# A change to a kernel

A Trainium2 kernel in raw Bass. Each change is traced through the code before it is run; then its result is given, and at the end why.

## The inputs

From the reference program:

~~~python
D_MODEL = 1024
BATCH = 1
SEQ = 1024
DEPTH = 2
GRID_W = 64
CTX_LEN = 256
HEAD_DIM = 64
ROPE_THETA = 10000.0
NORM_EPS = 1e-6
Q_BLOCK = 128
A_HEADS = 4
A_KV_HEADS = 2
B_HEADS = 4
B_QK_DIM = 32
B_V_DIM = 2 * B_QK_DIM
C_HEADS = 8
C_HEAD = 64
C_WIDTH = C_HEADS * C_HEAD
C_DECAY_LORA = 64
C_ICL_LORA = 64
C_GATE_LORA = 128
N_DIR = 2
C_GN_EPS = 64e-5
A_Q = A_HEADS * HEAD_DIM
A_KV = A_KV_HEADS * HEAD_DIM
B_Q = B_HEADS * 2 * B_QK_DIM
B_V = B_HEADS * B_V_DIM
C_SLICE = 3 * C_WIDTH + N_DIR * C_DECAY_LORA + N_DIR * C_ICL_LORA + C_GATE_LORA
IN_SPLITS = (A_Q, A_Q + A_KV, A_Q + 2 * A_KV, A_Q + 2 * A_KV + B_Q, A_Q + 2 * A_KV + 2 * B_Q, A_Q + 2 * A_KV + 2 * B_Q + B_V)
IN_WIDTH = A_Q + 2 * A_KV + 2 * B_Q + B_V + C_SLICE
MIX_WIDTH = A_HEADS * HEAD_DIM + B_HEADS * B_V_DIM + C_WIDTH
N_GROUPS = 4
EXPERTS_PER_GROUP = 8
N_EXPERTS = N_GROUPS * EXPERTS_PER_GROUP
TOP_K = 2
EXPERT_FF = 512
EXPERT_BLOCK = 128
~~~

The reference program's inputs, by name, type and shape:

~~~text
x: float32 [1, 1024, 1024]
c: float32 [1, 1024]
ctx: float32 [1, 256, 1024]
c_ctx: float32 [1024]
w_mod: float32 [2, 1024, 6144]
b_mod: float32 [2, 6144]
g_mix: float32 [2, 1024]
g_ffn: float32 [2, 1024]
w_in: float32 [2, 1024, 3200]
a_q_gain: float32 [2, 64]
a_k_gain: float32 [2, 64]
b_lq1: float32 [2, 32]
b_lk1: float32 [2, 32]
b_lq2: float32 [2, 32]
b_lk2: float32 [2, 32]
b_subln: float32 [2, 64]
c_mu: float32 [2, 1920]
c_w0: float32 [2, 2, 512]
c_w2: float32 [2, 2, 64, 512]
c_a0: float32 [2, 2, 512]
c_a2: float32 [2, 2, 64, 512]
c_g2: float32 [2, 128, 512]
c_k_k: float32 [2, 512]
c_k_a: float32 [2, 512]
c_r_k: float32 [2, 8, 64]
c_ln_w: float32 [2, 512]
c_ln_b: float32 [2, 512]
w_out: float32 [2, 1024, 1024]
r_w_group: float32 [2, 1024, 4]
r_b_group: float32 [2, 4]
r_w_expert: float32 [2, 1024, 32]
r_b_expert: float32 [2, 32]
e_w1: float32 [2, 32, 1024, 512]
e_w3: float32 [2, 32, 1024, 512]
e_w2: float32 [2, 32, 512, 1024]
g_final: float32 [1024]
~~~

## The kernel

This version passes the check below. Parts that the changes do not touch are left out, as marked.

~~~python
from contextlib import ExitStack, contextmanager
import numpy as np
import concourse.bass as bass
from concourse import mybir
F32 = mybir.dt.float32
I32 = mybir.dt.int32
U32 = mybir.dt.uint32
ALU = mybir.AluOpType
ACT = mybir.ActivationFunctionType
AX = mybir.AxisListType
ds = bass.ds
P = 128
D = 1024
DT = D // P
DEPTH = 2
SEQ = 1024
CTX = 256
TOK = SEQ + CTX
NT = TOK // P
CT = CTX // P
# ... lines 21 to 23 left out
HD = 64
A_Q, A_KV, B_Q, B_V = 256, 128, 256, 256
ATT = A_Q + 2 * A_KV + 2 * B_Q + B_V
CW = 512
CH = 8
# ... lines 29 to 32 left out
NG, EPG, NE, FF = 4, 8, 32, 512
# ... lines 34 to 36 left out
C = 64
NC_CTX = CTX // C
NC_LAT = SEQ // C
NZ = 2
ST = NZ * CH
PAD_ROWS = TOK + 3
SEGMENTS = {"ctx": (0, CT, 1), "lat": (CTX, LT, CTX + 2)}
def tokens_of(seg):
    return SEGMENTS[seg]
@contextmanager
def phase(nc):
    sems = []
    with ExitStack() as ctx:
        def sb(name, shape, dt=F32):
            return ctx.enter_context(nc.sbuf_tensor(nc_name(name), shape, dt))
# ... lines 52 to 76 left out
    cb, sb = table(32)
# ... lines 78 to 81 left out
    before = [i[:, None] < i[None, :], i[:, None] > i[None, :]]
# ... lines 83 to 114 left out
def modulation_phase(nc, net, ps):
    NW = 512
    NCH = 6 * D // NW
    ins = net.ins
    with phase(nc) as (sb, sem):
# ... lines 120 to 123 left out
        bias = [sb(f"bias{b}", [2, NW]) for b in range(2)]
# ... lines 125 to 128 left out
        w_used, sums, added, stored, zeroed, side = (sem(n) for n in
                                                     ("w_used", "sums", "added", "stored", "zeroed", "side"))
        with nc.Block() as block:
# ... lines 132 to 149 left out
            def _(act_e):
# ... lines 151 to 158 left out
                for layer in range(DEPTH):
                    with act_e.Fori(0, NCH // 2) as i:
                        for b in range(2):
                            n = (i * 2 + b)
                            act_e.wait_ge(added, n + (1 + layer * NCH))
                            act_e.dma_start(net.mod[layer][:, ds(n * NW, NW)], res[b][:]).then_inc(stored, 16)
                            act_e.wait_ge(stored, (n + (3 + layer * NCH)) * 16)
            @block.vector
            def _(dve):
# ... lines 168 to 170 left out
                for layer in range(DEPTH):
                    with dve.Fori(0, NCH // 2) as i:
                        for b in range(2):
                            n = (i * 2 + b)
                            dve.wait_ge(sums, n + (1 + layer * NCH))
                            dve.wait_ge(stored, (n + (1 + layer * NCH)) * 16)
                            dve.tensor_tensor(res[b][:], ps[0:2, b, :], bias[b][:], ALU.add).then_inc(added, 1)
            @block.tensor
            def _(pe):
                pe.wait_ge(act_done, 1)
                for layer in range(DEPTH):
                    with pe.Fori(0, NCH // 2) as i:
                        for b in range(2):
# ... lines 184 to 190 left out
                            mm.then_inc(sums, 1)
# ... lines 192 to 195 left out
def input_projection_phase(nc, net, ps, layer):
    ins = net.ins
    with phase(nc) as (sb, sem):
        w = sb("w", [P, DT, IN_W])
        ident = sb("ident", [P, P])
        gain = sb("gain", [P, D])
        G = sb("G", [P, 2, D])
        S = sb("S", [P, 2, D])
# ... lines 204 to 207 left out
        minus_half = sb("minus_half", [P, 1])
# ... lines 209 to 215 left out
        with nc.Block() as block:
            @block.sync
            def _(sp):
                sp.dma_start(ident[:], ins["k_ident"]).then_inc(c_in, 16)
# ... lines 220 to 225 left out
                for seg in ("ctx", "lat"):
                    r0, n, _ = tokens_of(seg)
                    with sp.Fori(0, n) as i:
                        sp.wait_ge(x_used, i + (1 + FIRST[seg]))
                        sp.dma_start(x[:], rows(net.x, i * P + r0)).then_inc(x_in, 16)
            @block.gpsimd
            def _(pool):
                pool.memset(minus_half[:], -0.5).then_inc(const_set, 1)
                pool.memset(zero[:], 0.0).then_inc(const_set, 1)
                pool.wait_ge(const_set, 2)
                if layer == 0:
                    pool.dma_start(net.ye[NE * P:].rearrange("(b p) n -> p b n", p=P),
                                   zero[:].unsqueeze(1).broadcast_to([P, OVER, D])).then_inc(ye_clear, 16)
                    pool.wait_ge(ye_clear, 16)
                for seg in ("ctx", "lat"):
                    with pool.Fori(0, tokens_of(seg)[1]) as i:
                        pool.wait_ge(mean_done, i + (1 + FIRST[seg]))
                        pool.tensor_tensor(small[:, 3:4], small[:, 1:2], minus_half[:], ALU.pow).then_inc(root_done, 1)
            @block.scalar
            def _(act):
# ... lines 246 to 249 left out
                for seg in ("ctx", "lat"):
                    _, n, pr = tokens_of(seg)
                    with act.Fori(0, n) as i:
# ... lines 253 to 255 left out
                        act.activation(hT[:, 4:8, :], ps[:, 1, :].rearrange("p (t n) -> p t n", n=P),
                                       ACT.Copy).then_inc(hT_done, 1)
                        act.wait_ge(stored, k * 16)
                        for c, (c0, cn) in enumerate(NCK):
                            act.wait_ge(prod, (k - 1) * len(NCK) + (c + 2))
                            act.activation(po[:, c0:c0 + cn], ps[:, 2 + c % 6, 0:cn], ACT.Copy).then_inc(out_done, 1)
# ... lines 262 to 265 left out
            def _(dve):
# ... lines 267 to 271 left out
                for seg in ("ctx", "lat"):
                    _, n, _ = tokens_of(seg)
                    j = 1 if seg == "ctx" else 0
                    with dve.Fori(0, n) as i:
# ... lines 276 to 278 left out
                        dve.scalar_tensor_tensor(h[:], x[:], 1.0, x[:], ALU.mult, ALU.mult, accum_out=small[:, 0:1])
# ... lines 280 to 292 left out
            def _(pe):
                pe.sem_inc(prod, 1)
                pe.wait_ge(c_in, 16 * 6)
                for seg in ("ctx", "lat"):
                    _, n, _ = tokens_of(seg)
                    with pe.Fori(0, n) as i:
                        k = i + (1 + FIRST[seg])
                        pe.wait_ge(h_done, k)
                        for t in range(DT):
                            tr = pe.transpose(ps[:, t // 4, (t % 4) * P:(t % 4 + 1) * P],
                                              h[:, t * P:(t + 1) * P], ident[:])
                            if t % 4 == 3:
                                tr.then_inc(hT_ps, 1)
                        pe.wait_ge(hT_done, k * 2)
                        pe.wait_ge(w_in, 16 * DT)
                        for c, (c0, cn) in enumerate(NCK):
# ... lines 309 to 313 left out
QK_W = A_Q + A_KV + 2 * B_Q
QB = QK_W // P
MAPS = 12
HEADS = 8
ORDER = [m for j in range(4) for m in (j, 4 + 2 * j, 5 + 2 * j)]
PLACE = [ORDER.index(m) for m in range(MAPS)]
HEAD_ORDER = [0, 4, 1, 5, 2, 6, 3, 7]
TURN = [HEAD_ORDER.index(h) for h in range(HEADS)]
def map_operands(m):
    return m, 2 if m < 4 else 5 + (m - 4) // 4
def attention_phase(nc, net, ps, layer):
    ins = net.ins
    lam_init = 0.8 - 0.6 * float(np.exp(-0.3 * layer))
    parts = [("ctx", CT)] * (layer < DEPTH - 1) + [("lat", NT)]
    tiles_before = {"ctx": 0, "lat": CT if layer < DEPTH - 1 else 0}
    n_tiles = tiles_before["lat"] + LT
    chunks_before = {"ctx": 0, "lat": tiles_before["lat"] * HEADS}
    with phase(nc) as (sb, sem):
        ident = sb("ident", [P, P])
        QKT = sb("QKT", [P, QB, TOK])
        V = sb("V", [P, NT, A_KV + B_V])
        gains = sb("gains", [P, 6, HD])
        sub_gain = sb("sub_gain", [P, 4, HD])
        lam_in = sb("lam_in", [P, 4, 32])
        lam_pr = sb("lam_pr", [P, 2, 32])
        lam_s = sb("lam_s", [P, 4])
        neg_lam = sb("neg_lam", [P, 1])
        qk = sb("qk", [P, QK_W])
        rope = sb("rope", [P, 2, ROPE_W])
# ... lines 343 to 361 stand in the diff
        qs_clear, pool_step = sem("qs_clear"), sem("pool_step")
        qs_done, scores, max_done, exp_done, comb_done = (
            sem(n) for n in ("qs_done", "scores", "max_done", "exp_done", "comb_done"))
        chunk_ps, pT_done, pv_done, o_used = sem("chunk_ps"), sem("pT_done"), sem("pv_done"), sem("o_used")
        y_mean, y_root, y_done, stored = sem("y_mean"), sem("y_root"), sem("y_done"), sem("stored")
        SCORE = [ps[:, 3 * s:3 * s + 3, :].rearrange("p b n -> p (b n)") for s in range(2)]
# ... lines 368 to 373 stand in the diff
                sp.dma_start(ident[:], ins["k_ident"]).then_inc(c_in, 16)
                for g, (src, n) in enumerate((("a_q_gain", 4), ("a_k_gain", 2))):
                    for h in range(n):
                        sp.dma_start(gains[:, 4 * g + h, :], ins[src][layer].partition_broadcast(P)
                                     ).then_inc(c_in, 16)
                for j, src in enumerate(("b_lq1", "b_lq2", "b_lk1", "b_lk2")):
                    sp.dma_start(lam_in[:, j, :], ins[src][layer].partition_broadcast(P)).then_inc(c_in, 16)
# ... lines 381 to 384 left out
                for seg in ("ctx", "lat"):
                    _, n, pr = tokens_of(seg)
                    with sp.Fori(0, n) as i:
# ... lines 388 to 392 left out
                        sp.dma_start(rope[:], table[ds(i * P, P), :, :]).then_inc(qk_in, 16)
                sp.sem_inc(stored, 16)
                for seg, _ in parts:
                    r0, n, _ = tokens_of(seg)
                    with sp.Fori(0, n) as i:
                        k = i + (1 + tiles_before[seg])
                        sp.wait_ge(y_done, k)
                        sp.dma_start(rows(net.y, i * P + r0)[:, 0:512], yo[:]).then_inc(stored, 16)
                sp.wait_ge(stored, (n_tiles + 1) * 16)
            @block.gpsimd
            def _(pool):
                for seg in ("ctx", "lat"):
                    _, n, pr = tokens_of(seg)
                    src = net.p[pr:pr + n * P, :].rearrange("(t p) n -> p t n", p=P)
# ... lines 407 to 431 stand in the diff
                act.activation(lam_s[:, 2:4], lam_s[:, 0:2], ACT.Exp).then_inc(lam_exp, 1)
                for seg in ("ctx", "lat"):
                    with act.Fori(0, tokens_of(seg)[1]) as i:
                        k = i + (1 + FIRST[seg])
                        act.wait_ge(mean_done, k)
                        act.activation(small[:, 2, :], small[:, 1, :], ACT.Sqrt).then_inc(root_done, 1)
                        act.wait_ge(qkr_ps, k * 2)
                        act.activation(QKT[:, 4:7, ds(i * P + FIRST[seg] * P, P)],
                                       ps[:, 1, 0:3 * P].rearrange("p (t n) -> p t n", n=P),
                                       ACT.Copy).then_inc(qkt_done, 1)
                act.sem_inc(pT_done, 1)
                for seg, kt in parts:
# ... lines 444 to 487 stand in the diff
                dve.wait_ge(c_in, 16 * 15)
                dve.tensor_tensor(lam_pr[:], lam_in[:, 0:2, :], lam_in[:, 2:4, :], ALU.mult)
                dve.drain()
                dve.tensor_reduce(lam_s[:, 0:2], lam_pr[:], AX.X, ALU.add).then_inc(lam_ready, 1)
                dve.tensor_scalar(sub_gain[:], sub_gain[:], 1.0 - lam_init, None, ALU.mult)
                dve.wait_ge(lam_exp, 1)
                dve.scalar_tensor_tensor(neg_lam[:], lam_s[:, 3:4], -lam_init, lam_s[:, 2:3],
                                         ALU.add, ALU.subtract)
                for seg in ("ctx", "lat"):
                    with dve.Fori(0, tokens_of(seg)[1]) as i:
                        k = i + (1 + FIRST[seg])
                        A, B = slice(0, 384), slice(384, QK_W)
                        dve.wait_ge(qk_in, k * 48)
                        dve.tensor_tensor(turned[:, A], qk[:, A], qk[:, A], ALU.mult)
                        dve.drain()
                        dve.tensor_reduce(small[:, 0, :], turned[:, A].rearrange("p (h d) -> p h d", d=HD),
                                          AX.X, ALU.add)
                        dve.drain()
                        dve.tensor_scalar(small[:, 1, :], small[:, 0, :], 1.0 / HD, EPS, ALU.mult, ALU.add
                                          ).then_inc(mean_done, 1)
                        dve.wait_ge(root_done, k)
                        dve.reciprocal(small[:, 3, :], small[:, 2, :])
                        dve.drain()
                        heads = qk[:, A].rearrange("p (h d) -> p h d", d=HD)
                        dve.tensor_tensor(heads, heads, small[:, 3, :].unsqueeze(2).broadcast_to([P, 6, HD]), ALU.mult)
# ... lines 513 to 515 left out
                        if seg == "lat":
                            for cols, q in ((A, 16), (B, 8)):
                                x4 = qk[:, cols].rearrange("p (b j q) -> p b j q", j=2, q=q)
                                t4 = turned[:, cols].rearrange("p (b j q) -> p b j q", j=2, q=q)
# ... lines 520 to 525 left out
                            dve.tensor_tensor(qk[:], qk[:], turned[:], ALU.add)
# ... lines 527 to 530 left out
                        dve.wait_ge(qkr_done, k * 2)
                        dve.sem_inc(qk_used, 1)
                        dve.wait_ge(qkr_ps, k * 2)
                        dve.tensor_copy(QKT[:, 0:4, ds(i * P + FIRST[seg] * P, P)],
                                        ps[:, 0, :].rearrange("p (t n) -> p t n", n=P)).then_inc(qkt_done, 1)
                dve.sem_inc(o_used, 1)
                for seg, kt in parts:
# ... lines 538 to 573 stand in the diff
                        dve.drain()
                        yb = yo[:, 256:512]
                        dve.tensor_tensor(ysq[:], yb, yb, ALU.mult)
                        dve.drain()
                        dve.tensor_reduce(yst[:, 0, :], ysq[:].rearrange("p (h d) -> p h d", d=HD), AX.X, ALU.add)
# ... lines 579 to 591 stand in the diff
                pe.sem_inc(qkt_done, 2)
                for seg in ("ctx", "lat"):
                    with pe.Fori(0, tokens_of(seg)[1]) as i:
                        k = i + (1 + FIRST[seg])
                        pe.wait_ge(qkr_done, k * 2)
                        pe.wait_ge(qkt_done, k * 2)
                        for t in range(QB):
                            tr = pe.transpose(ps[:, t // 4, (t % 4) * P:(t % 4 + 1) * P],
                                              qkr[:, t * P:(t + 1) * P], ident[:])
                            if t in (3, QB - 1):
                                tr.then_inc(qkr_ps, 1)
                pe.sem_inc(scores, 1)
                pe.sem_inc(chunk_ps, 1)
                pe.sem_inc(exp_done, 2)
                pe.sem_inc(pv_done, 2)
                pe.wait_ge(v_in, 64)
                pe.wait_ge(qkt_done, 2 * NT + 2)
                for seg, kt in parts:
# ... lines 610 to 662 stand in the diff
    return ap.rearrange("p (h d) -> p h d", d=HD)
def rwkv_input_phase(nc, net, ps, layer):
    ins = net.ins
    QW = CS // 4
    NCON = 9
    with phase(nc) as (sb, sem):
        ident = sb("ident", [P, P])
        shift, around = sb("shift", [P, P]), sb("around", [P, P])
        minus_half = sb("minus_half", [P, CH])
# ... lines 672 to 690 left out
        kka_done, kd_done, kd_sum_done, rks_done, bonus_done, outs_stored, c_first, halo_set, pool_step = (
            sem(n) for n in ("kka_done", "kd_done", "kd_sum_done", "rks_done", "bonus_done", "outs_stored",
                              "c_first", "halo_set", "pool_step"))
# ... lines 694 to 696 left out
        R, K, V = (lambda par, c=c: pfs[:, par, c * CW:(c + 1) * CW] for c in range(3))
        def steps(eng, step):
# ... lines 699 to 702 left out
            with eng.Fori(0, (NT - 2) // 2) as q:
# ... lines 704 to 707 left out
        with nc.Block() as block:
            @block.sync
            def _(sp):
                sp.dma_start(shift[:], ins["k_shift"]).then_inc(c_first, 16)
                sp.dma_start(around[:], ins["k_around"]).then_inc(c_first, 16)
                sp.dma_start(ident[:], ins["k_ident"]).then_inc(c_first, 16)
# ... lines 714 to 737 left out
            def _(pool):
                pool.memset(halo[:], 0.0).then_inc(halo_set, 1)
                pool.memset(minus_half[:], -0.5).then_inc(half_set, 1)
                pool.wait_ge(half_set, 1)
                pool.wait_ge(c_in, 16 * NCON)
                def step(i, has, par, nth):
# ... lines 744 to 749 left out
                    pool.sem_inc(pool_step, 1)
                    pool.tensor_tensor(kka[:], K(par(0)), ka_g[:], ALU.mult).then_inc(kka_done, 1)
                    pool.wait_ge(ss_done, k)
                    pool.sem_inc(pool_step, 1)
                    pool.tensor_tensor(st[:, 2, :], st[:, 1, :], minus_half[:], ALU.pow).then_inc(root_done, 1)
                    pool.wait_ge(root_done, k)
                    pool.tensor_tensor(rr[:], R(par(0)), rk_g[:], ALU.mult).then_inc(kka_done, 1)
# ... lines 757 to 763 left out
            def _(act):
# ... lines 765 to 768 left out
                def step(i, has, par, nth):
# ... lines 770 to 773 left out
                    if has(-1):
                        act.wait_ge(bonus_done, k - 1)
                        act.wait_ge(g_done, k - 1)
                        act.dma_start(rows(net.gb, (i - 1) * P), gbs[:, par(-1)].rearrange("p j c -> p (j c)")
                                      ).then_inc(gb_stored[par(-1)], 16)
                    if has(1):
                        act.wait_ge(pf_done, k + 1)
                        o = rows(net.scan, (i + 1) * P)
                        act.dma_start(o[:, SCAN_R:SCAN_R + CW], R(par(1))).then_inc(rv_stored[par(1)], 16)
                        act.dma_start(o[:, SCAN_V:SCAN_V + CW], V(par(1))).then_inc(rv_stored[par(1)], 16)
                        act.wait_ge(lt_ps, k + 1)
                        act.activation(lt[:, 0, :], ps[:, 4, 0:P], ACT.Tanh).then_inc(lt_done, 1)
                        act.activation(lt[:, 1, :], ps[:, 4, P:2 * P], ACT.Copy).then_inc(lt_done, 1)
                        act.activation(lt[:, 2, :], ps[:, 4, 2 * P:3 * P], ACT.Sigmoid).then_inc(lt_done, 1)
                    if has(0):
                        act.wait_ge(outs_stored, k * 64)
                        act.wait_ge(sig_done, k)
                        act.activation(l_out[:], pre[:, 0:2, :], ACT.Copy, scale=-DECAY).then_inc(l_done, 1)
                    if has(1):
                        act.wait_ge(g_ps, k + 1)
                        act.wait_ge(gb_stored[par(1)], (nth(1) + 1) * 16)
                        act.activation(gbs[:, par(1), 0, :], ps[:, 5, :], ACT.Copy).then_inc(g_done, 1)
# ... lines 796 to 810 left out
            def _(dve):
                dve.wait_ge(c_in, 16 * NCON)
                def step(i, has, par, nth):
# ... lines 814 to 822 left out
                    if has(-1):
# ... lines 824 to 826 left out
                        dve.wait_ge(gb_stored[par(-1)], (nth(-1) + 1) * 16)
# ... lines 828 to 867 left out
            def _(pe):
                pe.wait_ge(c_first, 16 * 3)
                def step(i, has, par, nth):
# ... lines 871 to 883 left out
                    for t in range(3):
                        tr = pe.transpose(ps[:, 4, t * P:(t + 1) * P],
# ... lines 886 to 898 left out
def scan_phase(nc, net, ps, layer):
    ins = net.ins
    PAIR = 2
    GR = PAIR * NZ
    TOP = LEVELS - 1
    with phase(nc) as (sb, sem):
        ident = sb("ident", [P, P])
# ... lines 906 to 909 left out
        ra, kb = sb("ra", [P, PAIR, NZ, CW]), sb("kb", [P, PAIR, NZ, CW])
# ... lines 911 to 917 left out
        at = sb("at", [P, 2, GR, CH, C])
        T, TT, YI = (sb(n, [P, GR, CH, C]) for n in ("T", "TT", "YI"))
        X = sb("X", [P, NZ, CH, C])
        state = sb("state", [C, 2, NZ, CH, C])
        yo = sb("yo", [C, PAIR, ST, C])
        hi = slice(C, P)
        pe_step, pool_step = sem("pe_step"), sem("pool_step")
# ... lines 925 to 928 left out
        turned, rac_done, kbc_done, g_ps, g_done, at_done, tt0_done = (
            sem(n) for n in ("turned", "rac_done", "kbc_done", "g_ps", "g_done", "at_done", "tt0_done"))
# ... lines 931 to 941 left out
        with nc.Block() as block:
# ... lines 943 to 1080 left out
            def _(pe):
# ... lines 1082 to 1084 left out
                for seg, n, r0, before in segs:
                    with pe.Fori(0, n // PAIR) as i:
# ... lines 1087 to 1103 left out
                        for j in range(PAIR):
                            for half, src in enumerate((rat, kbt)):
# ... lines 1106 to 1113 left out
                                for s in range(ST):
                                    tr = pe.transpose(ps[0:C, 4 * half + s // 4, (s % 4) * P:(s % 4 + 1) * P],
# ... lines 1116 to 1187 left out
def mix_output_phase(nc, net, ps, layer):
    ins = net.ins
    last = layer == DEPTH - 1
# ... lines 1191 to 1194 left out
    with phase(nc) as (sb, sem):
        ident = sb("ident", [P, P])
# ... lines 1197 to 1202 left out
        GA, G, S = sb("GA", [P, 2, D]), sb("G", [P, 2, D]), sb("S", [P, 2, D])
# ... lines 1204 to 1211 left out
        minus_half = sb("minus_half", [P, CH])
# ... lines 1213 to 1222 left out
        diff_done, exp_done, y_mid, y_aff, prod_used, lg_used, pool_step, half_set = (
# ... lines 1224 to 1235 left out
        with nc.Block() as block:
# ... lines 1237 to 1421 left out
            def _(pe):
                pe.wait_ge(c_in, 16 * NCON)
                def step(i, tile):
# ... lines 1425 to 1434 left out
                    if tile(-1):
                        pe.wait_ge(f_done, k - 1)
                        for t in range(DT):
                            tr = pe.transpose(ps[:, 4 + t // 4, (t % 4) * P:(t % 4 + 1) * P],
                                              f[:, t * P:(t + 1) * P], ident[:])
                        tr.then_inc(f_ps, 1)
                    if tile(1):
                        pe.wait_ge(y_done, k + 1)
                        for t in range(DT):
                            tr = pe.transpose(ps[:, t // 4, (t % 4) * P:(t % 4 + 1) * P], y[:, t * P:(t + 1) * P],
# ... lines 1445 to 1454 left out
def placement_phase(nc, net, ps, layer):
    ins = net.ins
    t0 = CT if layer == DEPTH - 1 else 0
    n = NT - t0
    with phase(nc) as (sb, sem):
        ident, before, ones = sb("ident", [P, P]), sb("before", [P, P]), sb("ones", [P, P])
# ... lines 1461 to 1463 left out
        both = sb("both", [P, NT, NE])
# ... lines 1465 to 1563 left out
def expert_phase(nc, net, ps, layer):
    ins = net.ins
    HF = FF // P
    with phase(nc) as (sb, sem):
        ident = sb("ident", [P, P])
# ... lines 1569 to 1577 left out
        yo = [sb(f"yo{b}", [P, D]) for b in range(2)]
        c_in, pool_step, act_step = sem("c_in"), sem("pool_step"), sem("act_step")
# ... lines 1580 to 1587 left out
        XB = lambda b: 6 * b
# ... lines 1589 to 1595 left out
        with nc.Block() as block:
# ... lines 1597 to 1680 left out
            def _(pe):
                pe.wait_ge(c_in, 16)
                pe.sem_inc(y_done, 2)
                def pair(i, before):
                    m = i + (1 + before // 2)
                    for b in range(2):
                        pe.wait_ge(x_in[b], m * 16)
                        for t in range(DT):
                            tr = pe.transpose(ps[:, XB(b) + t // 4, (t % 4) * P:(t % 4 + 1) * P],
# ... lines 1690 to 1701 left out
                    for b in range(2):
                        q = i * 2 + (b + before + 1)
                        pe.wait_ge(h_done, q)
                        for t in range(HF):
                            tr = pe.transpose(ps[:, 6 + b, t * P:(t + 1) * P], h[b][:, t:FF:HF], ident[:])
# ... lines 1707 to 1715 left out
def combine_phase(nc, net, ps, layer):
    ins = net.ins
    last = layer == DEPTH - 1
    segs = [("lat", 0)] if last else [("ctx", 0), ("lat", CT)]
    n_all = LT if last else NT
    with phase(nc) as (sb, sem):
# ... lines 1722 to 1728 left out
        c_in, x_in, used, idx_done, y_in, mean_done, root_done, o_done, stored, pool_step = (
            sem(n) for n in ("c_in", "x_in", "used", "idx_done", "y_in", "mean_done", "root_done", "o_done",
                             "stored", "pool_step"))
        with nc.Block() as block:
            @block.sync
            def _(sp):
# ... lines 1735 to 1738 left out
                for seg, before in segs:
                    r0, n, _ = tokens_of(seg)
# ... lines 1741 to 1744 left out
            def _(pool):
                for seg, before in segs:
                    r0, n, _ = tokens_of(seg)
# ... lines 1748 to 1755 left out
            def _(act):
                act.sem_inc(stored, 16)
                for seg, before in segs:
                    r0, n, _ = tokens_of(seg)
# ... lines 1760 to 1830 left out
    with (nc.psum_tensor("ps", [P, 8, 512], F32) as ps_t, nc.sbuf_tensor("chosen", [P, NT, 2, NE], F32) as chosen,
          nc.sbuf_tensor("gate", [P, NT, 2], F32) as gate, nc.sbuf_tensor("row", [P, NT, 2], U32) as row,
          nc.sbuf_tensor("blocks", [1, OVER + 1], I32) as blocks):
        ps = ps_t[:]
# ... lines 1835 to 1855 left out
~~~

## The check

Each version is built for the chip and then run in the instruction-level simulator with its race detector on. The run must end, and the outputs must be finite and agree with the reference within bounds. A version can fail by a data race, a semaphore race, a deadlock, NaN or inf, wrong values, a read of memory that it has not written, or a refusal by the build. The simulator fills memory that was never written with NaN and refuses most reads of bytes that still belong to an earlier tile. The race detector takes semaphore waits and drains, with what follows from them, as order. Queue order serves between TensorE's matmuls and transposes, except in the row-tile case below; on another engine it does not order a compute instruction's write after an earlier compute instruction's read, whatever the distance. It also counts as data races, when nothing orders them, two engines on one PSUM bank and 32-partition quadrant, reads included; two matmuls from different row tiles of one tiling mode into one bank and quadrant; and two Pool instructions in which different Q7 cores both read or both write the same 16 partitions, the cores being counted from each operand's start partition. A wait on an engine's compute instruction covers its earlier compute instructions. Most reads of SBUF or PSUM bytes last written under another tensor's name are refused, padding included.

## Change 1, to the kernel above

~~~diff
--- before.py
+++ after.py
@@ -343,19 +343,20 @@
         turned = sb("turned", [P, QK_W])
         qkr = sb("qkr", [P, QK_W])
         small = sb("small", [P, 4, 6])
-        qs = sb("qs", [P, MAPS, P])
+        qs = [sb(f"qs{n}", [P, MAPS, P]) for n in range(2)]
         p_a, p_b1 = sb("p_a", [P, TOK]), sb("p_b1", [P, TOK])
         p_b0 = [sb(f"p_b0_{n}", [P, TOK]) for n in range(2)]
         weights = lambda h: p_a if h < 4 else p_b0[h % 2]
         pT = [sb(f"pT{s}", [P, TOK]) for s in range(2)]
         mx = sb("mx", [P, MAPS])
         nm = sb("nm", [P, MAPS])
-        sums = sb("sums", [P, MAPS])
+        sums = sb("sums", [P, 2, MAPS])
         cs = sb("cs", [P, 3, 4])
         rs = sb("rs", [P, HEADS])
         yo = sb("yo", [P, HEADS * HD])
         ysq = sb("ysq", [P, 4 * HD])
-        yst = sb("yst", [P, 4, 4])
+        yst = sb("yst", [P, 3, 4])
+        minus_half = sb("minus_half", [P, 6])
         c_in, v_in, lam_ready, lam_exp = sem("c_in"), sem("v_in"), sem("lam_ready"), sem("lam_exp")
         qk_in, qk_used, mean_done, root_done, qkr_done, qkr_ps, qkt_done = (
             sem(n) for n in ("qk_in", "qk_used", "mean_done", "root_done", "qkr_done", "qkr_ps", "qkt_done"))
@@ -368,6 +369,14 @@
         def turn_chunks(kt):
             return [(t, min(4, kt - t)) for t in range(0, kt, 4)]
         O = ps[:, 7, :]
+        def tiles(eng, n, tile):
+            tile(0, 0, True, False)
+            if n == 2:
+                return tile(1, 1, False, True)
+            with eng.Fori(0, (n - 2) // 2) as q:
+                for o in (1, 2):
+                    tile(q * 2 + o, o % 2, False, False)
+            tile(n - 1, 1, False, True)
         with nc.Block() as block:
             @block.sync
             def _(sp):
@@ -407,25 +416,50 @@
                     t0 = FIRST[seg]
                     pool.dma_start(V[:, t0:t0 + n, 0:A_KV], src[:, :, 384:512]).then_inc(v_in, 16)
                     pool.dma_start(V[:, t0:t0 + n, A_KV:], src[:, :, 1024:1280]).then_inc(v_in, 16)
-                pool.memset(qs[:], 0.0).then_inc(qs_clear, 1)
-                pool.wait_ge(qs_clear, 1)
+                for q in qs:
+                    pool.memset(q[:], 0.0).then_inc(qs_clear, 1)
+                pool.memset(minus_half[:], -0.5).then_inc(qs_clear, 1)
+                pool.wait_ge(qs_clear, 3)
                 pool.wait_ge(qkt_done, 2 * NT + 2)
                 for seg, kt in parts:
                     r0, n, _ = tokens_of(seg)
-                    with pool.Fori(0, n) as i:
+                    def queries(i, par):
                         k = i + (1 + tiles_before[seg])
-                        pool.wait_ge(scores, (k - 1) * MAPS + 1)
+                        if not isinstance(i, int) or i >= 2:
+                            pool.wait_ge(scores, (k - 2) * MAPS + 1)
+                        else:
+                            pool.wait_ge(scores, tiles_before[seg] * MAPS + 1)
+                        if not isinstance(k, int) or k > 1:
+                            pool.wait_ge(qs_done, (k - 1) * 6)
                         pool.sem_inc(pool_step, 1)
                         for kv in range(2):
                             r = slice(64 * kv, 64 * kv + 64)
-                            pool.tensor_copy(qs[r, 2 * kv:2 * kv + 2, :], QKT[r, 0:2, ds(i * P + r0, P)]
+                            pool.tensor_copy(qs[par][r, 2 * kv:2 * kv + 2, :], QKT[r, 0:2, ds(i * P + r0, P)]
                                              ).then_inc(qs_done, 1)
                         pool.wait_ge(qs_done, (k - 1) * 6 + 2)
                         pool.sem_inc(pool_step, 1)
-                        for n in range(4):
-                            r = slice(32 * n, 32 * n + 32)
-                            pool.tensor_copy(qs[r, 4 + n:MAPS:4, :], QKT[r, 3:5, ds(i * P + r0, P)]
+                        for b in range(4):
+                            r = slice(32 * b, 32 * b + 32)
+                            pool.tensor_copy(qs[par][r, 4 + b:MAPS:4, :], QKT[r, 3:5, ds(i * P + r0, P)]
                                              ).then_inc(qs_done, 1)
+                    def root(k):
+                        pool.wait_ge(y_mean, k)
+                        pool.sem_inc(pool_step, 1)
+                        pool.tensor_tensor(yst[:, 2, :], yst[:, 1, :], minus_half[:, 0:4], ALU.pow).then_inc(y_root, 1)
+                    def tile(i, par, first, last):
+                        k = i + (1 + tiles_before[seg])
+                        if first:
+                            queries(i, par)
+                        else:
+                            pool.wait_ge(qs_done, k * 6)
+                            root(k - 1)
+                            pool.wait_ge(y_root, k - 1)
+                        if last:
+                            root(k)
+                            pool.wait_ge(y_root, k)
+                        else:
+                            queries(i + 1, 1 - par)
+                    tiles(pool, n, tile)
             @block.scalar
             def _(act):
                 act.wait_ge(lam_ready, 1)
@@ -444,44 +478,48 @@
                     nk = kt * P
                     chunks = turn_chunks(kt)
                     per_tile, k0, base = HEADS * len(chunks), tiles_before[seg], chunks_before[seg]
-                    with act.Fori(0, tokens_of(seg)[1]) as i:
+                    def exp(k, m, par, first):
+                        act.wait_ge(max_done, (k - 1) * MAPS + (PLACE[m] + 1))
+                        if m % 2 == 0 or m < 4:
+                            if m in (0, 4):
+                                turned = 0 if first else (TURN[3] if m == 0 else TURN[6]) + 1 - HEADS
+                            elif m < 4:
+                                turned = TURN[m - 1] + 1
+                            else:
+                                turned = TURN[2 + m // 2 - 2] + 1 if m >= 8 else 0
+                            act.wait_ge(chunk_ps, (k - k0 - 1) * per_tile + (base + turned * len(chunks) + 1))
+                            dst = p_a if m < 4 else p_b0[(m // 2) % 2]
+                        else:
+                            act.wait_ge(comb_done, (k - 1) * 4 + ((m - 5) // 2 + 1))
+                            dst = p_b1
+                        scale = (HD if m < 4 else 32) ** -0.5
+                        act.activation(dst[:, 0:nk], SCORE[PLACE[m] % 2][:, 0:nk], ACT.Exp, bias=nm[:, m:m + 1],
+                                       scale=scale, accum_out=sums[:, par, m:m + 1]).then_inc(exp_done, 1)
+                    def take(k, h):
+                        act.wait_ge(pv_done, (k - 1) * HEADS + (TURN[h] + 1))
+                        for c, (t, n) in enumerate(chunks):
+                            at = TURN[h] * len(chunks) + c
+                            act.wait_ge(chunk_ps, (k - k0 - 1) * per_tile + (base + at + 2))
+                            act.activation(pT[h // 4][:, t * P:(t + n) * P], ps[:, 6, 0:n * P],
+                                           ACT.Copy).then_inc(pT_done, 1)
+                    def tile(i, par, first, last):
                         k = i + (1 + tiles_before[seg])
-                        def exp(m):
-                            act.wait_ge(max_done, (k - 1) * MAPS + (PLACE[m] + 1))
-                            if m < 4:
-                                turned = TURN[m - 1] + 1 if m else 0
-                                act.wait_ge(chunk_ps, base + (k - k0 - 1) * per_tile + (turned * len(chunks) + 1))
-                                dst = p_a
-                            elif m % 2 == 0:
-                                turned = TURN[2 + m // 2 - 2] + 1 if m >= 8 else 0
-                                act.wait_ge(chunk_ps, base + (k - k0 - 1) * per_tile + (turned * len(chunks) + 1))
-                                dst = p_b0[(m // 2) % 2]
-                            else:
-                                act.wait_ge(comb_done, (k - 1) * 4 + ((m - 5) // 2 + 1))
-                                dst = p_b1
-                            scale = (HD if m < 4 else 32) ** -0.5
-                            act.activation(dst[:, 0:nk], SCORE[PLACE[m] % 2][:, 0:nk], ACT.Exp, bias=nm[:, m:m + 1],
-                                           scale=scale, accum_out=sums[:, m:m + 1]).then_inc(exp_done, 1)
-                        def take(h):
-                            act.wait_ge(pv_done, (k - 1) * HEADS + (TURN[h] + 1))
-                            for c, (t, n) in enumerate(chunks):
-                                at = TURN[h] * len(chunks) + c
-                                act.wait_ge(chunk_ps, base + (k - k0 - 1) * per_tile + (at + 2))
-                                act.activation(pT[h // 4][:, t * P:(t + n) * P], ps[:, 6, 0:n * P],
-                                               ACT.Copy).then_inc(pT_done, 1)
+                        if first:
+                            exp(k, 0, par, first)
+                            exp(k, 4, par, first)
                         for j in range(4):
-                            if j == 0:
-                                exp(0)
-                            exp(4 + 2 * j)
                             if j > 0:
-                                take(3 + j)
-                            exp(5 + 2 * j)
-                            take(j)
+                                exp(k, 4 + 2 * j, par, first)
+                                take(k, 3 + j)
+                            exp(k, 5 + 2 * j, par, first)
+                            take(k, j)
                             if j < 3:
-                                exp(j + 1)
-                        take(7)
-                        act.wait_ge(y_mean, k)
-                        act.activation(yst[:, 2, :], yst[:, 1, :], ACT.Sqrt).then_inc(y_root, 1)
+                                exp(k, j + 1, par, first)
+                        if not last:
+                            exp(k + 1, 0, 1 - par, False)
+                            exp(k + 1, 4, 1 - par, False)
+                        take(k, 7)
+                    tiles(act, tokens_of(seg)[1], tile)
             @block.vector
             def _(dve):
                 dve.sem_inc(comb_done, 1)
@@ -538,36 +576,29 @@
                     nk = kt * P
                     chunks = turn_chunks(kt)
                     per_tile, k0, base = HEADS * len(chunks), tiles_before[seg], chunks_before[seg]
-                    with dve.Fori(0, tokens_of(seg)[1]) as i:
-                        k = i + (1 + tiles_before[seg])
-                        def find_max(m):
-                            scale = (HD if m < 4 else 32) ** -0.5
-                            dve.wait_ge(scores, (k - 1) * MAPS + (PLACE[m] + 1) + 1)
-                            dve.tensor_reduce(mx[:, m:m + 1], SCORE[PLACE[m] % 2][:, 0:nk], AX.X, ALU.max)
-                            dve.drain()
-                            dve.tensor_scalar(nm[:, m:m + 1], mx[:, m:m + 1], -scale, None, ALU.mult
-                                              ).then_inc(max_done, 1)
-                        def combine(j):
-                            m = 4 + 2 * j
-                            dve.wait_ge(exp_done, (k - 1) * MAPS + (PLACE[m + 1] + 3))
-                            dve.reciprocal(cs[:, 0, j:j + 1], sums[:, m + 1:m + 2])
-                            dve.drain()
-                            dve.scalar_tensor_tensor(cs[:, 2, j:j + 1], cs[:, 0, j:j + 1], sums[:, m:m + 1],
-                                                     neg_lam[:], ALU.mult, ALU.mult)
-                            dve.drain()
-                            dve.scalar_tensor_tensor(p_b0[j % 2][:, 0:nk], p_b1[:, 0:nk], cs[:, 2, j:j + 1],
-                                                     p_b0[j % 2][:, 0:nk], ALU.mult, ALU.add).then_inc(comb_done, 1)
-                        for j in range(4):
-                            find_max(j) if j == 0 else None
-                            find_max(4 + 2 * j)
-                            find_max(5 + 2 * j)
-                            find_max(j + 1) if j < 3 else None
-                            combine(j)
-                        dve.reciprocal(rs[:, 0:4], sums[:, 0:4])
-                        dve.reciprocal(rs[:, 4:8], sums[:, 4:12:2])
+                    def find_max(k, m):
+                        scale = (HD if m < 4 else 32) ** -0.5
+                        dve.wait_ge(scores, (k - 1) * MAPS + (PLACE[m] + 1) + 1)
+                        dve.tensor_reduce(mx[:, m:m + 1], SCORE[PLACE[m] % 2][:, 0:nk], AX.X, ALU.max)
+                        dve.drain()
+                        dve.tensor_scalar(nm[:, m:m + 1], mx[:, m:m + 1], -scale, None, ALU.mult
+                                          ).then_inc(max_done, 1)
+                    def combine(k, j, par):
+                        m = 4 + 2 * j
+                        dve.wait_ge(exp_done, (k - 1) * MAPS + (PLACE[m + 1] + 3))
+                        dve.reciprocal(cs[:, 0, j:j + 1], sums[:, par, m + 1:m + 2])
+                        dve.drain()
+                        dve.scalar_tensor_tensor(cs[:, 2, j:j + 1], cs[:, 0, j:j + 1], sums[:, par, m:m + 1],
+                                                 neg_lam[:], ALU.mult, ALU.mult)
+                        dve.drain()
+                        dve.scalar_tensor_tensor(p_b0[j % 2][:, 0:nk], p_b1[:, 0:nk], cs[:, 2, j:j + 1],
+                                                 p_b0[j % 2][:, 0:nk], ALU.mult, ALU.add).then_inc(comb_done, 1)
+                    o3 = yo[:].rearrange("p (h d) -> p h d", d=HD)
+                    def divide(k, par):
+                        dve.reciprocal(rs[:, 0:4], sums[:, par, 0:4])
+                        dve.reciprocal(rs[:, 4:8], sums[:, par, 4:12:2])
                         dve.drain()
                         dve.wait_ge(pv_done, k * HEADS + 2)
-                        o3 = yo[:].rearrange("p (h d) -> p h d", d=HD)
                         dve.wait_ge(stored, k * 16)
                         dve.tensor_tensor(o3, O.rearrange("p (h d) -> p h d", d=HD),
                                           rs[:].unsqueeze(2).broadcast_to([P, HEADS, HD]), ALU.mult).then_inc(o_used, 1)
@@ -579,13 +610,36 @@
                         dve.drain()
                         dve.tensor_scalar(yst[:, 1, :], yst[:, 0, :], 1.0 / HD, EPS, ALU.mult, ALU.add
                                           ).then_inc(y_mean, 1)
+                    def normalise(k):
                         dve.wait_ge(y_root, k)
-                        dve.reciprocal(yst[:, 3, :], yst[:, 2, :])
-                        dve.drain()
                         dve.tensor_tensor(o3[:, 4:8, :], o3[:, 4:8, :],
-                                          yst[:, 3, :].unsqueeze(2).broadcast_to([P, 4, HD]), ALU.mult)
+                                          yst[:, 2, :].unsqueeze(2).broadcast_to([P, 4, HD]), ALU.mult)
                         dve.drain()
                         dve.tensor_tensor(o3[:, 4:8, :], o3[:, 4:8, :], sub_gain[:], ALU.mult).then_inc(y_done, 1)
+                    def tile(i, par, first, last):
+                        k = i + (1 + tiles_before[seg])
+                        if first:
+                            find_max(k, 0)
+                            find_max(k, 4)
+                        for j in range(4):
+                            if j > 0:
+                                find_max(k, 4 + 2 * j)
+                            find_max(k, 5 + 2 * j)
+                            if j == 0 and not first:
+                                divide(k - 1, 1 - par)
+                            if j < 3:
+                                find_max(k, j + 1)
+                            elif not last:
+                                find_max(k + 1, 0)
+                            if j == 0 and not first:
+                                normalise(k - 1)
+                            combine(k, j, par)
+                        if last:
+                            divide(k, par)
+                            normalise(k)
+                        else:
+                            find_max(k + 1, 4)
+                    tiles(dve, tokens_of(seg)[1], tile)
             @block.tensor
             def _(pe):
                 pe.wait_ge(c_in, 16 * 15)
@@ -610,53 +664,73 @@
                     nk = kt * P
                     chunks = turn_chunks(kt)
                     per_tile, k0, base = HEADS * len(chunks), tiles_before[seg], chunks_before[seg]
-                    with pe.Fori(0, tokens_of(seg)[1]) as i:
+                    def turn_chunk(k, h, c):
+                        t0, n = chunks[c]
+                        at = TURN[h] * len(chunks) + c
+                        pe.wait_ge(pT_done, (k - k0 - 1) * per_tile + (base + at + 1))
+                        for t in range(n):
+                            tr = pe.transpose(ps[:, 6, t * P:(t + 1) * P],
+                                              weights(h)[:, (t0 + t) * P:(t0 + t + 1) * P], ident[:])
+                        tr.then_inc(chunk_ps, 1)
+                    def work(m=None, h=None, q=None):
+                        if m is not None:
+                            k, mp = m
+                            pe.wait_ge(exp_done, (k - 1) * MAPS + (PLACE[mp] + 1))
+                            slot, kb = map_operands(mp)
+                        if h is not None:
+                            kh, hd = h
+                            if hd < 4:
+                                pe.wait_ge(exp_done, (kh - 1) * MAPS + (PLACE[hd] + 3))
+                            else:
+                                pe.wait_ge(comb_done, (kh - 1) * 4 + (hd - 4 + 2))
+                        for n, c in enumerate(range(0, nk, 512)):
+                            if h is not None:
+                                turn_chunk(kh, hd, n)
+                            if m is not None:
+                                w = min(512, nk - c)
+                                mm = pe.matmul(SCORE[PLACE[mp] % 2][:, c:c + w], q[:, slot, :],
+                                               QKT[:, kb, c:c + w], start=True, stop=True)
+                        if m is not None:
+                            mm.then_inc(scores, 1)
+                    def weigh(k, h):
+                        pe.wait_ge(pT_done, (k - k0 - 1) * per_tile + (base + (TURN[h] + 1) * len(chunks) + 1))
+                        v0 = HD * (h // 2) if h < 4 else A_KV + HD * (h - 4)
+                        for t in range(kt):
+                            mm = pe.matmul(O[:, h * HD:(h + 1) * HD], pT[h // 4][:, t * P:(t + 1) * P],
+                                           V[:, t, v0:v0 + HD], start=(t == 0), stop=(t == kt - 1))
+                        mm.then_inc(pv_done, 1)
+                    def tile(i, par, first, last):
                         k = i + (1 + tiles_before[seg])
-                        def turn_chunk(h, c):
-                            t0, n = chunks[c]
-                            at = TURN[h] * len(chunks) + c
-                            pe.wait_ge(pT_done, base + (k - k0 - 1) * per_tile + (at + 1))
-                            for t in range(n):
-                                tr = pe.transpose(ps[:, 6, t * P:(t + 1) * P],
-                                                  weights(h)[:, (t0 + t) * P:(t0 + t + 1) * P], ident[:])
-                            tr.then_inc(chunk_ps, 1)
-                        def work(m=None, h=None):
-                            if m is not None:
-                                pe.wait_ge(exp_done, (k - 1) * MAPS + (PLACE[m] + 1))
-                                q, kb = map_operands(m)
-                            if h is not None and h < 4:
-                                pe.wait_ge(exp_done, (k - 1) * MAPS + (PLACE[h] + 3))
-                            elif h is not None:
-                                pe.wait_ge(comb_done, (k - 1) * 4 + (h - 4 + 2))
-                            for n, c in enumerate(range(0, nk, 512)):
-                                if h is not None:
-                                    turn_chunk(h, n)
-                                if m is not None:
-                                    w = min(512, nk - c)
-                                    mm = pe.matmul(SCORE[PLACE[m] % 2][:, c:c + w], qs[:, q, :],
-                                                   QKT[:, kb, c:c + w], start=True, stop=True)
-                            if m is not None:
-                                mm.then_inc(scores, 1)
-                        def weigh(h):
-                            pe.wait_ge(pT_done, base + (k - k0 - 1) * per_tile + ((TURN[h] + 1) * len(chunks) + 1))
-                            v0 = HD * (h // 2) if h < 4 else A_KV + HD * (h - 4)
-                            for t in range(kt):
-                                mm = pe.matmul(O[:, h * HD:(h + 1) * HD], pT[h // 4][:, t * P:(t + 1) * P],
-                                               V[:, t, v0:v0 + HD], start=(t == 0), stop=(t == kt - 1))
-                            mm.then_inc(pv_done, 1)
-                        pe.wait_ge(qs_done, k * 6)
-                        work(m=0)
+                        q = qs[par]
+                        if first:
+                            pe.wait_ge(qs_done, k * 6)
+                            work(m=(k, 0), q=q)
+                            work(m=(k, 4), q=q)
+                            work(m=(k, 5), q=q)
+                        else:
+                            work(m=(k, 5), h=(k - 1, 7), q=q)
+                            weigh(k - 1, 7)
                         for j in range(4):
-                            work(m=4 + 2 * j)
-                            work(m=5 + 2 * j, h=3 + j if j > 0 else None)
                             if j > 0:
-                                weigh(3 + j)
-                            work(m=j + 1 if j < 3 else None, h=j)
+                                work(m=(k, 4 + 2 * j), q=q)
+                                work(m=(k, 5 + 2 * j), h=(k, 3 + j), q=q)
+                                weigh(k, 3 + j)
+                            if j < 3:
+                                work(m=(k, j + 1), h=(k, j), q=q)
+                            elif last:
+                                work(h=(k, 3))
+                            else:
+                                pe.wait_ge(qs_done, k * 6 + 6)
+                                work(m=(k + 1, 0), h=(k, 3), q=qs[1 - par])
                             if j == 0:
                                 pe.wait_ge(o_used, k)
-                            weigh(j)
-                        work(h=7)
-                        weigh(7)
+                            weigh(k, j)
+                        if last:
+                            work(h=(k, 7))
+                            weigh(k, 7)
+                        else:
+                            work(m=(k + 1, 4), q=qs[1 - par])
+                    tiles(pe, tokens_of(seg)[1], tile)
 SCAN_R, SCAN_V, SCAN_A, SCAN_B, SCAN_K, SCAN_L = 0, CW, 2 * CW, 3 * CW, 5 * CW, 7 * CW
 DECAY = float(np.exp(np.float32(-0.5)))
 def heads_of(ap, n=CH):
~~~

### Trace

1. Hunks in order.
 - Buffers: `qs` becomes two tiles, `sums` gains a parity dimension, `yst` shrinks to 3 rows, and `minus_half [P, 6]` is new.
 - `tiles` helper: peels the first and last tile and unrolls the middle by two.
 - Pool: clears both `qs`, fills `qs[par]` one tile ahead, and computes the root with `pow`.
 - ACT: exps of maps 0 and 4 of tile k+1 precede `take(k, 7)`; the Sqrt goes.
 - DVE: `find_max` runs ahead; `divide` and `normalise` of tile k-1 move into tile k.
 - PE: maps 0 and 4 of k+1 are issued in tile k; head 7 of k-1 is turned with map 5 of k. Banks stay 0-2, 3-5, 6 and 7.

2. Constants. ORDER is 0,4,5,1,6,7,2,8,9,3,10,11. TURN is 0→0, 4→1, 1→2, 5→3, 2→4, 6→5, 3→6, 7→7. With n=2 the tiles are 0 (par 0) and 1 (par 1). With n=8: tile 0, then q=0..2 gives 1..6 with parities 1,0, then tile 7 with par 1. Parity always equals i % 2, and no tile is missed.

3. Do the three engines keep ORDER across a tile boundary? PE issues m0,m4,m5, then 1,6,7,2,8,9,3,10,11, (k+1,0),(k+1,4), and the next tile starts with 5. DVE `find_max` and ACT `exp` give the same list. The counters `scores`, `max_done` and `exp_done` therefore stay aligned with PLACE. PE's wait `(k - 1) * MAPS + (PLACE[mp] + 1)`, with 2 seeded, means the exp two places earlier. For (k+1,0) that is map 10, the last user of slot 0. The SCORE banks have one user at a time, since `exp` waits for `max_done`.

4. Can `p_a` or `p_b0` be overwritten too early? For m=0, not first, `turned` = 7-8 = -1. In layer 1, k=2 gives 24-3+1 = 22, against a seed of 1 plus 21 chunks through TURN 6, which is head 3, the last user of `p_a`. For m=4, `turned` = -2 gives 19, which is 18 chunks through TURN 5, head 6, the last user of `p_b0[0]`. Map 6 waits for 25, all of tile 1 including head 7 on `p_b0[1]`. Map 5 writes `p_b1` after `comb_done >= 4(k-1)+1`, which includes `combine(k-1, 3)`. Map 8 waits for two heads and map 10 for four, covering heads 4 and 5. All closed.

5. `sums`: who rewrites a half before it is read? `divide(k-1)` reads `sums[1-par]` after `find_max(k, 5)`. ACT next writes that half in `exp(k+1, 0)`, which waits for the max of (k+1,0), later on DVE than `divide(k-1)`; a wait covers earlier instructions. The values exist because `combine(k-1, 3)` waited for all 12 exps plus 2.

6. `qs` on Pool. For i ≥ 2 the wait is `(k - 2) * MAPS + 1`, all scores of tile k-2, the last user of that parity. For i < 2 it is `tiles_before * 12 + 1`: 1 for a first segment, 25 for lat in layer 0, covering both ctx tiles. First call k=1 waits for scores 1, then copies to `qs_done` 6; k=2 waits 6 and reaches 12. PE waits for k*6 in a first tile and `k * 6 + 6` before map 0 of k+1. Middle k=4: PE waits 30, which `queries` of k=5 supplies. Zero padding in both tiles comes from the memsets, ordered by `qs_clear >= 3`.

7. Do different Pool cores collide? The copies starting at partitions 0 and 64 precede those at 32*b, with `qs_done >= (k - 1) * 6 + 2` between. The next `queries` waits for `(k - 1) * 6`. `root` on 128 partitions follows `qs_done >= k * 6`, and the next `queries` follows `y_root >= k - 1`. The last tile's `root(k)` is also awaited before the next segment. The Trainium skill's GPSIMD reference says consecutive Pool instructions are no barrier between cores; here each change of start partition that could overlap has its semaphore. The two initial 64-partition copies touch disjoint partitions.

8. Is there a deadlock at the boundary?
 - PE `work((k,5), h=(k-1,7))` needs exp (k,0) and `combine(k-1, 3)`. DVE runs that combine after `find_max(k, 0)`, whose score was issued with head 3.
 - Chunk 1 of head 7 needs ACT's take of chunk 0. ACT gets there after `exp(k, 4)`, which needs `find_max(k, 4)`, run just after the combine. PE issued map 4 already.
 - DVE then does `find_max(k, 5)` and `divide(k-1)`, which needs `weigh(k-1, 7)`; PE issues that before map 1.
 - `normalise(k-1)` needs Pool's root, which needs `y_mean` from `divide(k-1)` and queries of k, already finished. Pool then fills k+1, needed by PE only at j=3.
 No cycle.

9. Bank 7 and `pT`: PE waits `o_used >= k` before `weigh(k, 0)`; seed 1 plus k-1 divides. `divide(k)` waits `pv_done >= 8k + 2`, all eight heads. Work between them targets other banks. `take` waits `(k-1)*8 + TURN + 1`, two seeded, so the same `pT` was consumed two heads earlier. Bank 6 alternates through `pT_done` and `chunk_ps`. Each head's start clears only bits while no other O group is open.

10. DVE and Pool on `yst` and `yo`. `divide(k)` writes `yst[:, 1]` after `normalise(k-1)` waited for `y_root`. Pool writes row 2 for k only after `y_mean >= k`, later on DVE than the reader of k-1. Before `yo` is rewritten, `stored >= k * 16` (SP seed 16) requires the DMA of k-1 to have landed. The squaring read of `yb` is drained before `normalise` writes in place. `rs`, `cs` and `mx` reuse lies across several drains. Row 3 of `yst` has no remaining printed reader.

11. Segment switch in layer 0. Ctx ends with head 7 turned: `chunk_ps` = 1+16. Lat has k0=2 and base=16, so a first exp waits for 17 exactly. Map 0 at k=3 waits for `exp_done` 25, place 10 of tile 2. `o_used >= 3` follows `divide(2)`, run in the last ctx tile.

12. Build and numerics. Growth is about 6.2 KB; the large printed tiles (QKT 35840 B, V 15360 B, both `qs` 12288 B, six probability tiles 30720 B) leave wide room. `pow` by -0.5 replaces Sqrt plus reciprocal, in the fp32 SBUF form that the input projection uses. Pool touches no PSUM. The local `turned` in `exp` is assigned in every branch that reads it. Tile indices are plain ints or loop expressions, and the `isinstance` tests handle both.

13. No fault was found. The riskiest access is `exp(k+1, 4)` into `p_b0[0]` while head 7 is still pending; the wait with `TURN[6] + 1 - HEADS` closes it, and `p_b0[1]` is left alone until map 6. The forecast is a pass, with leftover doubt about how the builder takes mixed int and expression waits.

Verdict before the run: it passes the check (chance of passing: 88 in 100).

### Result

The version passed the check.

## Why change 1 passed

A near version failed with a data race:

~~~text
RaceCondition: Serialization hazard (Pool instruction with Q7 core 4 reading SBUF partitions 64-79 then Pool instruction with Q7 core 0 reading SBUF partitions 64-79): the earlier instruction is Pool instruction #41 and engine Pool is only synchronized with Pool instructions through #40 when the current instruction issues; two Q7 cores both reading, or both writing, the same 16 SBUF partitions at the same time can corrupt data and hang the Pool engine (seen on trn2 hardware). Make the Pool engine wait for the earlier instruction's completion before it issues the current one.
Earlier instruction:
[cut]
~~~

From that version to this one:

~~~diff
--- before.py
+++ after.py
@@ -457,4 +457,5 @@
                         if last:
                             root(k)
+                            pool.wait_ge(y_root, k)
                         else:
                             queries(i + 1, 1 - par)
~~~

The easiest place to break is Pool's segment change in layer 0. `root(2)` ends ctx with a `pow` whose operands start at partition 0, so core 4 serves partitions 64-79. The next Pool work is `queries` for lat, k=3. Its `kv=1` copy reads `QKT[r, 0:2, ...]` from start partition 64, so core 0 serves 64-79.

The waits in `queries` do not cover the root. `scores` is asked for `2 * 12 + 1 = 25` and `qs_done` for `(3 - 1) * 6 = 12`; neither is incremented by the root. The added `pool.wait_ge(y_root, k)` after `root(k)` makes Pool wait for `y_root` 2 first.

The near version lacks only that line. Its message names Q7 core 4, then core 0, both reading partitions 64-79, with Pool synchronized only through #40 when #41 is the earlier one. The likely pair is `root(2)` and the `kv=1` copy; the ids are not tied to source lines in print.

In the other tiles `pool.wait_ge(y_root, k - 1)` already stands between root and `queries`. The deciding rule, that two different Q7 cores both reading, or both writing, the same 16 partitions need a wait or an explicit drain between them, comes from the message and the stated check. The Trainium skill's GPSIMD reference agrees that consecutive Pool instructions are no barrier between cores.

On a chip. No chip run of this version is shown, and a pass in the simulator leaves that open.

The trace in hindsight. The forecast was right. Step 7 decided it: it lists the Pool start partitions and says "The last tile's `root(k)` is also awaited before the next segment", the exact line the near version lacks. 

Recounted: chunk waits 22, 19 and 25 in layer 1; `scores` 25, `exp_done` 25, `chunk_ps` 17 and `o_used` 3 at the ctx to lat change; growth of 6200 bytes.

Step 13 put the most risk on `exp(k+1, 4)`, while the near version broke at the Pool boundary closed in step 7. The result settles step 13's doubt about mixed integer and expression waits for this build and simulator. No step rested on a guess about left-out lines.

To carry over. When a Pool loop is peeled and a full-partition instruction ends one segment while the next segment starts with copies at partition 64, check for a wait that follows from that last instruction's completion, such as one on its own semaphore; waits that earlier work already satisfies, like those on `scores` and `qs_done` here, do not cover it.
